# A change to a kernel

A Trainium2 kernel in raw Bass. Each change is traced through the code before it is run; then its result is given, and at the end why.

## The inputs

From the reference program:

~~~python
D_MODEL = 1024
BATCH = 1
SEQ = 256
DEPTH = 2
DEC_BATCH = 8
DEC_SEQ = 1
PAST_LEN = 2048
PAGE_SIZE = 128
N_MIXERS = 2
N_RWKV = (DEPTH + 1) // 2
N_MLA = DEPTH // 2
RW_HEAD = 64
RW_HEADS = D_MODEL // RW_HEAD
RW_DECAY_LORA = 64
RW_AAA_LORA = 64
RW_MV_LORA = 32
RW_GATE_LORA = 128
RW_GN_EPS = 64e-5
MLA_HEADS = 16
MLA_Q_LORA = 384
MLA_KV_LORA = 256
MLA_NOPE = 64
MLA_ROPE = 32
MLA_V = 64
MLA_SCALE = (MLA_NOPE + MLA_ROPE) ** -0.5
ROPE_THETA = 10000.0
Q_BLOCK = 128
PEER_HEADS = 8
PEER_N_KEYS = 128
PEER_N_EXPERTS = PEER_N_KEYS * PEER_N_KEYS
PEER_TOPK = 16
PEER_D_KEY = 256
PEER_BLOCK = 128
NORM_EPS = 1e-6
kernel_name = 'rwkv7_mla_peer_hybrid_step'
F32 = jnp.float32
~~~

The reference program's inputs, by name, type and shape:

~~~text
x_prompt: float32 [1, 256, 1024]
x_sample: float32 [8, 1, 1024]
cache_ckv: float32 [1, 160, 128, 256]
cache_kpe: float32 [1, 160, 128, 32]
page_table: int32 [8, 16]
state_wkv: float32 [1, 8, 16, 64, 64]
state_shift: float32 [1, 8, 1024]
norm_mix: float32 [2, 1024]
norm_ffn: float32 [2, 1024]
rw_mu: float32 [1, 6, 1024]
rw_w_in: float32 [1, 3, 1024, 1024]
rw_w0: float32 [1, 1024]
rw_w1: float32 [1, 1024, 64]
rw_w2: float32 [1, 64, 1024]
rw_a0: float32 [1, 1024]
rw_a1: float32 [1, 1024, 64]
rw_a2: float32 [1, 64, 1024]
rw_v0: float32 [0, 1024]
rw_v1: float32 [0, 1024, 32]
rw_v2: float32 [0, 32, 1024]
rw_g1: float32 [1, 1024, 128]
rw_g2: float32 [1, 128, 1024]
rw_k_k: float32 [1, 1024]
rw_k_a: float32 [1, 1024]
rw_r_k: float32 [1, 16, 64]
rw_ln_w: float32 [1, 1024]
rw_ln_b: float32 [1, 1024]
rw_w_out: float32 [1, 1024, 1024]
mla_w_in: float32 [1, 1024, 672]
mla_q_norm: float32 [1, 384]
mla_kv_norm: float32 [1, 256]
mla_w_qb: float32 [1, 384, 1536]
mla_w_kvb: float32 [1, 256, 2048]
mla_qn_nope: float32 [1, 64]
mla_qn_rope: float32 [1, 32]
mla_kn_nope: float32 [1, 64]
mla_kn_rope: float32 [1, 32]
mla_w_out: float32 [1, 1024, 1024]
peer_w_q: float32 [2, 1024, 2048]
peer_sub_keys: float32 [2, 2, 128, 128]
peer_u: float32 [2, 16384, 1024]
peer_v: float32 [2, 16384, 1024]
~~~

## The kernel

This version passes the check below. Parts that the changes do not touch are left out, as marked.

~~~python
from contextlib import ExitStack
import numpy as np
import concourse.bass as bass
from concourse import mybir
F32 = mybir.dt.float32
F32R = mybir.dt.float32r
F16 = mybir.dt.float16
I32 = mybir.dt.int32
U32 = mybir.dt.uint32
ALU = mybir.AluOpType
ACT = mybir.ActivationFunctionType
AX = mybir.AxisListType
P = 128
D = 1024
DC = D // P
NP_ = 256
NS = 8
T = NP_ + NS
HEADS = 16
CH = 64
NCH = NP_ // CH
QL, KVL, ROPE = 384, 256, 32
QC = QL // P
SCALE = (64 + 32) ** -0.5
EPS = 1e-6
GN_EPS = 64e-5
NPAGE = 16
PAGES = NS * NPAGE
POOL = (5 * PAGES + 3) // 4
NSLOT = 16
POOL_SLOTS = range(1, NSLOT - 1, 2)
# ... lines 32 to 50 left out
HALF = P // 2
# ... lines 52 to 120 left out
class Seen:
    def __init__(self, eng):
        self.eng, self.n = eng, {}
    def next(self, sem, k=1):
        v = self.n.get(id(sem), 0) + k
        self.n[id(sem)] = v
        self.eng.wait_ge(sem, v)
    def passed(self, sem, k):
        self.n[id(sem)] = self.n.get(id(sem), 0) + k
    def count(self, sem):
        return self.n.get(id(sem), 0)
def build(nc, x_t, shift_t, vecs, consts, wmasks, rope, wstream, sub_keys, mla_w, page_table, cache_t, cache_n,
          state, y_out, ckv_out, kpe_out, wkv_p_out, shift_out, wkv_s_out):
    ctx = ExitStack()
    with ctx:
        def sb(name, cols, dt=F32):
            return ctx.enter_context(nc.sbuf_tensor(name, [P, cols], dt))
        def sem(name):
            return ctx.enter_context(nc.semaphore(name))
# ... lines 140 to 145 left out
        ARENA = KEY_AT + OHT * P // 2 + 5 * T // 2 + 2 * T
        XN_AT = HID - DC * T
        FIXED = XN_AT - 3 * T - 4 * P
        STAGE_AT = ARENA - NSTAGE
        arena = sb("arena", ARENA)
# ... lines 151 to 161 left out
        ps = ctx.enter_context(nc.psum_tensor("ps", [P, 8, 512], F32))
# ... lines 163 to 166 left out
        def C(name, n=P):
            if name in SCOL:
                return stage[:, SCOL[name]:SCOL[name] + n]
            return cst[:, CCOL[name]:CCOL[name] + n]
# ... lines 171 to 177 left out
        top, end = [0], [STAGE_AT]
        def A(cols, *dims):
            if top[0] < HID and top[0] + cols > FIXED:
                top[0] = HID
            a = arena[:, top[0]:top[0] + cols]
            top[0] += cols
            assert top[0] <= end[0], top[0]
            if len(dims) == 2:
                return a.rearrange("p (a b) -> p a b", b=dims[1])
            if len(dims) == 3:
                return a.rearrange("p (a b c) -> p a b c", b=dims[1], c=dims[2])
            return a
        N3 = DC * T
# ... lines 191 to 223 left out
        top[0] = rw_top
# ... lines 225 to 230 left out
        top[0] = rw_top
# ... lines 232 to 242 left out
        top[0] = 0
        H = arena[:, 0:HID].rearrange("p (n t) -> p n t", n=P)
        def halves(name, cols, at):
            assert at + cols <= ARENA
            return nc.alloc_sbuf_tensor_at(name, [P, cols], F32R, offset=arena_at + 4 * at)
# ... lines 248 to 255 left out
        PASSES = ((0, 0), (0, 1), (1, 0))
# ... lines 257 to 265 left out
        top[0], end[0] = LEAD_U * T, ARENA
        idx = A(3 * T, 3, T)
        rest = A(T)
        S = A(2 * 16 * P, 2, 16, P)
# ... lines 270 to 287 left out
        top[0] = OH_AT
# ... lines 289 to 301 left out
        sels = A(3 * TOPK, 3, TOPK)[0:SR]
        selx = A(3 * P)[0:SR].rearrange("p (j h k) -> p j h k", j=3, h=PH)
        smaxs = A(1)[0:SR]
        assert top[0] <= KEY_AT
# ... lines 306 to 331 stand in the diff
        qrz = A(NS * HEADS, NS, HEADS)
        prodn = A(DC * NS, DC, NS)
        prodr = A(4 * NS, 4, NS)
# ... lines 335 to 353 stand in the diff
        consts_in = sem("consts_in")
        more_in = sem("more_in")
        slot_in = [sem(f"slot_in{i}") for i in range(RING)]
        tile_used = sem("tile_used")
        bank_free = [sem(f"bank_free{i}") for i in range(8)]
        for_act = sem("for_act")
        for_dve = sem("for_dve")
        dve_step = sem("dve_step")
        act_step = sem("act_step")
        sq_ready = sem("sq_ready")
        rsq_in = sem("rsq_in")
        rsq_out = sem("rsq_out")
# ... lines 366 to 424 left out
        pr_exp = sem("pr_exp")
# ... lines 426 to 432 left out
        qm_ready = sem("qm_ready")
        neg_ready = sem("neg_ready")
        p_ready = sem("p_ready")
        pt_ready = sem("pt_ready")
        o_ready = sem("o_ready")
        oT_copied = sem("oT_copied")
        qs_ready = sem("qs_ready")
        qp_ready = sem("qp_ready")
        page_in = [sem(f"page_in{i}") for i in range(4)]
        page_used = sem("page_used")
        sqp_ready = sem("sqp_ready")
        sqp_used = sem("sqp_used")
        m1_ready = sem("m1_ready")
        dg_ready = sem("dg_ready")
        pr_in = sem("pr_in")
        natp_in = [sem(f"natp_in{i}") for i in range(NSLOT)]
        ukhi_ready = sem("ukhi_ready")
        uk_ready = sem("uk_ready")
        pghi_ready = sem("pghi_ready")
        pg_ready = sem("pg_ready")
# ... lines 453 to 459 stand in the diff
            phys = eng.value_load(ptab[0:1, bass.ds(at, 1)], min_val=0, max_val=POOL - 1)
            eng.dma_start(dst, stream[bass.ds(phys, 1), :, :].rearrange("o p n -> (o p) n")).then_inc(signal, 16)
        @block.sync
        def _(sp):
# ... lines 464 to 485 left out
            def experts(first):
                for half in range(2):
                    n, at = first + HALF * half, first + P * half
# ... lines 489 to 491 left out
                for half in range(2):
                    n, at = first + P + HALF * half, first + P * half
# ... lines 494 to 503 left out
        def _(pool):
# ... lines 505 to 518 left out
            def own(ins):
                steps[0] += 1
                ins.then_inc(st_step, 1)
                pool.wait_ge(st_step, steps[0])
# ... lines 523 to 554 left out
            pool.dma_start(scr_y.rearrange("b (h v) -> (b h) v", h=HEADS), y_smp).then_inc(ysm_out, 16)
# ... lines 556 to 561 left out
            pool.dma_start(arena[:, 0:2 * 2 * D + DC * KVL], mla_w).then_inc(mla_in, 16)
            pool.dma_start(cs.rearrange("p a b -> p (a b)"), rope.rearrange("p a b -> p (a b)")).then_inc(mla_in, 16)
            pool.dma_start(stage, consts[:, NCONST:]).then_inc(mla_in, 16)
            pool.dma_start(skb, sub_keys).then_inc(skb_in, 16)
            pool.wait_ge(kp_ready, 1)
# ... lines 567 to 584 stand in the diff
            pool.wait_ge(wkv_sent, 16)
            pool.wait_ge(lat_sent, 32)
            pool.wait_ge(y_sent, 16)
        @block.tensor
        def _(pe):
            w = Seen(pe)
            taken = [0] * 8
            def take(b, n=1):
                if taken[b]:
                    pe.wait_ge(bank_free[b], taken[b])
                taken[b] += n
# ... lines 596 to 598 left out
            def mm(out, lhsT, rhs, start=True, stop=True, **kw):
                return nc.tensor.matmul(out, lhsT, rhs, start=start, stop=stop, **kw)
# ... lines 601 to 610 left out
            def head_spread(rs):
                w.next(root_ready)
                for c in range(DC):
                    take(c)
                    mm(ps[:, c, 0:T], C("of_head", D)[0:HEADS, c * P:(c + 1) * P], rs).then_inc(for_dve, 1)
# ... lines 616 to 632 left out
            def turn(out, src, rows=P):
                return nc.tensor.transpose(out, src, C("ident")[0:rows, 0:rows])
            def peer(layer):
# ... lines 636 to 639 left out
                for g in range(16 + 1):
# ... lines 641 to 646 left out
                    if g >= 1:
# ... lines 648 to 653 left out
                        last.then_inc(for_act, 1)
# ... lines 655 to 658 left out
                last.then_inc(for_act, 1)
# ... lines 660 to 742 left out
            for name, src, rows in [("w2", lw, 64), ("a2", la, 64), ("g2", lg, 128)]:
                w.next(lora_ready)
                wt = tile(TILES[name])
                for o in range(DC):
                    take(o % 4)
                    last = mm(ps[:, o % 4, 0:T], wt[0:rows, o, :], src[0:rows, :])
                    last.then_inc(tile_used if o == DC - 1 else for_act, 1)
# ... lines 750 to 758 left out
            def sample_rows(js):
                w.next(smp_ready)
                for j in js:
                    for half in range(2):
# ... lines 763 to 766 left out
                        last.then_inc(for_act, 1)
# ... lines 768 to 776 left out
            def chunk_products(c):
# ... lines 778 to 781 left out
                last.then_inc(for_act, 1)
# ... lines 783 to 798 left out
            def begin(x):
# ... lines 800 to 806 left out
                last.then_inc(for_act, 1)
# ... lines 808 to 814 left out
                last.then_inc(for_act, 1)
# ... lines 816 to 822 left out
            def level_z(x, lev):
# ... lines 824 to 830 left out
                last.then_inc(for_act, 1)
            def level_x(x, lev):
# ... lines 833 to 844 left out
                last.then_inc(for_act, 1)
            def solve(x):
# ... lines 847 to 852 left out
                last.then_inc(for_act, 1)
            def chunk_maps(x):
# ... lines 855 to 860 left out
                for j in range(2):
                    at = lambda part: slice(part * P + j * CH, part * P + (j + 1) * CH)
# ... lines 863 to 894 left out
            for cc in range(1, NCH):
                w.next(state_ready)
                cols = slice(cc * 64, cc * 64 + 64)
                for kind in range(2):
                    for h in range(2):
                        b = 2 * kind + h
                        take(b)
                        pr = slice(64 * h, 64 * h + 64)
# ... lines 903 to 935 left out
            mm(ps[:, 2, 0:T], C("bd32"), sqb[:, 5, :]).then_inc(for_dve, 1)
            w.next(lat_ready)
            take(3)
            mm(ps[:, 3, 0:T], C("rot"), kp).then_inc(for_dve, 1)
            project(TILES["qb"], 12, cq, kc=QC)
            for o in range(DC):
# ... lines 942 to 944 left out
                last.then_inc(for_act, 1)
            for j in range(2):
                for half in range(2):
# ... lines 948 to 952 left out
                    last.then_inc(for_act, 1)
            for _ in range(2):
                w.next(stat_ready)
                head_roots(sqb, rs_mla)
            w.next(stat_ready)
            group_sums(sqb, 4, C("bd32"))
            w.next(heads_ready)
            for i in range(4):
# ... lines 961 to 999 stand in the diff
                for c in range(DC):
                    o = cc * P + c * 16
                    last = mm(ps[:, 0, o:o + 16], w_ukT[:, c, cc * P:(cc + 1) * P],
# ... lines 1003 to 1005 left out
            for h in range(HEADS):
                o = ps[:, 1, h * NS:(h + 1) * NS]
                mm(o, C(f"half{h % 2}"), prodn[:, h // 2, :], True, False)
# ... lines 1009 to 1061 stand in the diff
                for r in range(NS):
                    last = mm(ps[:, 2, c * P + r * HEADS:c * P + (r + 1) * HEADS], acc_row[:, r, c * P:(c + 1) * P], fold)
            last.then_inc(for_dve, 1)
            w.next(acc_ready)
            take(4)
            take(5)
            for h in range(HEADS):
                pr = slice(64 * (h % 2), 64 * (h % 2) + 64)
# ... lines 1070 to 1078 left out
        def _(dve):
# ... lines 1080 to 1082 left out
            def own(ins):
                steps[0] += 1
                ins.then_inc(dve_step, 1)
                dve.wait_ge(dve_step, steps[0])
            def tell(*sems):
                for s in sems:
                    dve.sem_inc(s, 1)
            def tt(out, a, b, op):
                return v.tensor_tensor(out, a, b, op)
            def root(x):
                v.reciprocal(x, x).then_inc(rsq_in, 1)
                w.next(rsq_out)
# ... lines 1095 to 1172 left out
            def gates(pace):
                for i in range(2):
# ... lines 1175 to 1177 left out
                    tt(best, best, smax[:, i].broadcast_to([P, PH, TOPK]), ALU.subtract).then_inc(gate_in, 1)
# ... lines 1179 to 1184 left out
                tt(ts16s, ts16s, smaxs.broadcast_to([SR, TOPK]), ALU.subtract).then_inc(gate_in, 1)
# ... lines 1186 to 1195 left out
                def take(i, k):
                    return v.tensor_reduce(sel[:, i, k, :], eqs[k].rearrange("p h (a b) -> p (h a) b", a=TOPK), AX.X,
                                           ALU.add)
                for i in range(2):
# ... lines 1200 to 1215 left out
                    tt(sel[:, i, 2, :].rearrange("p (h k) -> p h k", h=PH), best,
                       sums.broadcast_to([P, PH, TOPK]), ALU.mult).then_inc(sel_ready, 1)
# ... lines 1218 to 1233 left out
                tt(selx, sels.unsqueeze(2).broadcast_to(wide),
                   C("head_of", PH)[0:SR].unsqueeze(1).unsqueeze(3).broadcast_to(wide), ALU.mult).then_inc(sel_ready, 1)
                w.next(sel_ready)
            def peer(layer):
                row_norm(f"norm_ffn{layer}")
                w.next(xhi_ready)
                tt(x_lo[:, :], xnbuf, x_hi[:, :].bitcast(F32), ALU.subtract).then_inc(xlo_ready, 1)
# ... lines 1241 to 1245 left out
                def lower(e, it=0):
                    dve.wait_ge(hi_ready, it * 15 + (lo0 + e + 1))
                    n = u0 + e
                    tt(lower_of(n), slot(n).rearrange("p c m -> p (c m)"), upper_of(e).bitcast(F32),
                       ALU.subtract).then_inc(lo_ready, 1)
# ... lines 1251 to 1340 left out
            def sample_sums(c):
                qd = c // 2
                if c % 2 == 0:
                    w.next(st_kk)
                    v.tensor_reduce(skk, st_tmp, AX.X, ALU.add).then_inc(st_sum, 1)
                else:
                    w.next(st_rr)
                    v.tensor_reduce(y_smp[:, 16 * qd:16 * qd + 16], st_tmp, AX.X, ALU.add).then_inc(st_done, 1)
# ... lines 1349 to 1467 left out
            for cc in range(1, NCH):
                cols = slice(cc * 64, cc * 64 + 64)
                for h in range(2):
                    w.next(for_dve)
                    pr = slice(64 * h, 64 * h + 64)
# ... lines 1473 to 1475 left out
                for h in range(2):
                    pr = slice(64 * h, 64 * h + 64)
                    own(tt(Pst[pr], ps[pr, 2 + h, :].rearrange("p (c v) -> p c v", c=DC), Hk[pr, :, cc, :], ALU.add))
                    tell(bank_free[2 + h])
                tt(Pst, Pst, lamb(cc), ALU.mult).then_inc(state_ready, 1)
# ... lines 1481 to 1515 left out
            for x, gain in ((qn, "qn_nope"), (kn, "kn_nope")):
                tt(sqb, x, x, ALU.mult).then_inc(stat_ready, 1)
                head_roots(rs_mla, lambda rs, a: v.tensor_scalar(rs, a, 1.0 / 64, EPS, ALU.mult, ALU.add),
                           lambda c, a: v.scalar_tensor_tensor(x[:, c, :], x[:, c, :], V(gain), a, ALU.mult, ALU.mult))
            tt(sqb[:, 0:4, :], qr, qr, ALU.mult).then_inc(stat_ready, 1)
# ... lines 1521 to 1526 left out
            own(tt(qr, qr, both(cs[:, 0, :]), ALU.mult))
            own(tt(qr, qr, sqb[:, 0:4, :], ALU.add))
            tell(heads_ready)
            def masked_query(h):
                s = h % 2
                v.tensor_scalar(qm[s][:, 0, :], qn[:, h // 2, 0:NP_], C(f"half{h % 2}", 1), None, ALU.mult)
# ... lines 1533 to 1558 stand in the diff
            for h in range(2):
                v.tensor_scalar(qgm[:, :, h, :], qs, V("kn_nope"), C(f"half{h}", 1), ALU.mult, ALU.mult)
            for m in range(4):
                last = v.tensor_scalar(qrz.rearrange("p b (g m) -> p m g b", m=4)[:, m], rs_, C(f"quar{m}", 1), None,
# ... lines 1563 to 1570 left out
            own(v.tensor_scalar(small[:, 3, :].rearrange("p (b h) -> p h b", h=HEADS),
                                ps[:, 1, 0:P].rearrange("p (h b) -> p h b", h=HEADS), SCALE, None, ALU.mult))
            tell(bank_free[0], bank_free[1], qp_ready)
            w.next(ukhi_ready)
# ... lines 1575 to 1640 stand in the diff
            tell(bank_free[2])
            new = ckv[:, :, NP_:T].unsqueeze(3).broadcast_to([P, 2, NS, HEADS])
            for c in range(2):
                own(tt(cnew[:, c], new[:, c], bh(3), ALU.mult))
                own(tt(accT[:, c], accT[:, c], cnew[:, c], ALU.add))
# ... lines 1646 to 1648 left out
            for h in range(2):
                pr = slice(64 * h, 64 * h + 64)
# ... lines 1651 to 1657 left out
        def _(act):
            w = Seen(act)
            steps = [0]
            def own(ins):
                steps[0] += 1
                ins.then_inc(act_step, 1)
                act.wait_ge(act_step, steps[0])
            def fn(out, in_, func=ACT.Copy, **kw):
                return nc.scalar.activation(out, in_, func, **kw)
            def tell(*sems):
                for s in sems:
                    act.sem_inc(s, 1)
            def row_norm():
                fn(xnbuf, xbuf[:, :], ACT.Square).then_inc(sq_ready, 1)
                root(rsb[:, 0:T])
            def root(x):
                w.next(rsq_in)
                fn(x, x, ACT.Sqrt).then_inc(rsq_out, 1)
            def peer(layer):
# ... lines 1677 to 1740 left out
                for n in range(LEAD_U):
                    if n == EXP_AT:
                        for i in range(2):
                            w.next(gate_in)
                            fn(ts16[:, i], ts16[:, i], ACT.Exp).then_inc(gate_exp, 1)
                        w.next(gate_in)
                        fn(ts16s, ts16s, ACT.Exp).then_inc(gate_exp, 1)
# ... lines 1748 to 1778 left out
            def sample_rows(js):
                for j in js:
                    for half in range(2):
                        b = 4 + (2 * j + half) % 4
                        at = (j % 2) * D + half * 512
# ... lines 1784 to 1816 left out
            fn(smp[:, 5, :, :], ld_t[:, :, NP_:T], ACT.Exp).then_inc(smp_decay, 1)
# ... lines 1818 to 1820 left out
            fn(Bb, cum[1], ACT.Exp, scale=-1.0).then_inc(e_ready, 1)
# ... lines 1822 to 1828 left out
            def chunk_rows(x):
                w.next(for_act)
                rows = ps[:, 0, :].rearrange("p (i j h n) -> p i j h n", i=2, j=2, h=2)
# ... lines 1832 to 1879 left out
            fn(sqb[:, 5, :], kp, ACT.Square).then_inc(sq_ready, 1)
# ... lines 1881 to 1889 left out
            for j in range(2):
                for half in range(2):
                    w.next(for_act)
                    own(fn(vr[:, j, half * 512:(half + 1) * 512], ps[:, 2 * j + half, :]))
                    tell(bank_free[2 * j + half])
            tell(proj_copied)
# ... lines 1896 to 1914 stand in the diff
                    own(fn(o_t[:, half * 4:half * 4 + 4, j * P:(j + 1) * P],
# ... lines 1916 to 1954 stand in the diff
    from concourse.bass_utils import run_bass_kernel_spmd as _run
    f = {k: np.asarray(a) for k, a in inputs.items()}
    con = np.ascontiguousarray
    def chunks(x):
# ... lines 1959 to 2005 left out
    w_uk, w_uv = kvb[:, :, :64].reshape(KVL, D), kvb[:, :, 64:].reshape(KVL, D)
# ... lines 2007 to 2010 left out
    cache_t = con(np.concatenate([ckv_pool.transpose(0, 2, 1).reshape(POOL, 2, P, P).transpose(0, 2, 1, 3),
# ... lines 2012 to 2039 left out
~~~

## The check

Each version is built for the chip and then run in the instruction-level simulator with its race detector on. The run must end, and the outputs must be finite and agree with the reference within bounds. A version can fail by a data race, a semaphore race, a deadlock, NaN or inf, wrong values, a read of memory that it has not written, or a refusal by the build. The simulator fills memory that was never written with NaN and refuses most reads of bytes that still belong to an earlier tile.

## Change 1, to the kernel above

~~~diff
--- before.py
+++ after.py
@@ -306,26 +306,29 @@
         top[0], end[0] = 0, STAGE_AT
         w_uk = A(2 * D, 2, D)
         w_uv = A(2 * D, 2, D)
+        ukT_at = top[0]
         w_ukT = A(DC * KVL, DC, KVL)
         cs = A(2 * T, 2, T)
         cq = A(3 * T, 3, T)
         ckv = A(2 * T, 2, T)
         kp = A(T)
-        qn_at = top[0]
         qn = A(N3, DC, T)
-        kn_at = top[0]
         kn = A(N3, DC, T)
         qr = A(4 * T, 4, T)
+        sqb_at = top[0]
         sqb = A(N3, DC, T)
         rs8 = A(N3, DC, T)
-        vr_at = top[0]
         vr = A(2 * D, 2, D)
+        o_at = top[0]
         o_t = A(N3, DC, T)
         qm = [A(512, 2, 256) for _ in range(2)]
-        Sm = [A(384) for _ in range(2)]
-        PTs = [A(384) for _ in range(2)]
+        flat_of = lambda x: x.rearrange("p a b -> p (a b)")
+        Sm = [flat_of(cq)[:, i * 384:(i + 1) * 384] for i in range(2)]
+        PTs = flat_of(cs)[:, 0:384]
         mxl = [A(8) for _ in range(2)]
-        o_row = A(2 * D, 2, D)
+        o_row = w_uk
+        cpT = [A(384, 3, P) for _ in range(4)]
+        sqp = [A(D) for _ in range(2)]
         rs_mla = A(T)[0:HEADS]
         qgm = A(DC * 2 * NS, DC, 2, NS)
         qp = A(2 * NS * HEADS, 2, NS, HEADS)
@@ -335,19 +338,16 @@
         NPG = PAGES * HEADS
         SN = A(2 * NPG, PAGES, 2 * HEADS)
         SS = A(NPG, PAGES, HEADS)
-        sqp = [o_row[:, j, :] for j in range(2)]
         small = A(10 * P, 10, P)
-        cpT = [x.rearrange("p (a b) -> p a b", a=3) for x in Sm + PTs]
         accT = A(2 * P, 2, NS, HEADS)
         cnew = A(2 * P, 2, NS, HEADS)
         PRf = rs8.rearrange("p c t -> p (c t)")
         acc_row = SS.rearrange("p g h -> p (g h)").rearrange("p (r n) -> p r n", r=NS)
         fold = small[:, 7, 0:HEADS]
         PR = rs8.rearrange("p c t -> p (c t)")[:, 0:NPG].rearrange("p (g h) -> p g h", h=HEADS)
-        cpN = [a[:, i * KVL:(i + 1) * KVL] for a in (sqb.rearrange("p c t -> p (c t)"),
-                                                     w_ukT.rearrange("p c n -> p (c n)")) for i in range(8)]
-        uk_hi, uk_lo = halves("uk_hi", 2 * D, vr_at), halves("uk_lo", 2 * D, kn_at)
-        pg_hi, pg_lo = halves("pg_hi", 4 * KVL, qn_at), halves("pg_lo", 4 * KVL, qn_at + 4 * KVL)
+        cpN = [flat_of(x)[:, i * KVL:(i + 1) * KVL] for x in (qn, kn) for i in range(8)]
+        uk_hi, uk_lo = halves("uk_hi", 2 * D, sqb_at), halves("uk_lo", 2 * D, ukT_at)
+        pg_hi, pg_lo = halves("pg_hi", 4 * KVL, o_at), halves("pg_lo", 4 * KVL, o_at + 4 * KVL)
         uk_half = [a[:, :].rearrange("p (c n) -> p c n", c=2) for a in (uk_hi, uk_lo)]
         pg_half = [a[:, :].rearrange("p (g c n) -> p g c n", g=4, c=2) for a in (pg_hi, pg_lo)]
         ptab = ctx.enter_context(nc.sbuf_tensor("ptab", [1, PAGES], I32))
@@ -453,7 +453,16 @@
         natp_used = sem("natp_used")
         acc_ready = sem("acc_ready")
         rows_ready = sem("rows_ready")
+        head_s = sem("head_s")
+        head_t = sem("head_t")
+        head_o = sem("head_o")
+        keys_made = sem("keys_made")
+        chain_made = sem("chain_made")
+        sum_ready = sem("sum_ready")
+        fold_made = sem("fold_made")
         oall_ready = sem("oall_ready")
+        of_req = lambda x, q: x[:, q * NPAGE:(q + 1) * NPAGE, :]
+        sm = lambda i, q: small[:, i, q * HEADS:(q + 1) * HEADS]
         block = ctx.enter_context(nc.Block())
         marks = {}
         def page(eng, stream, at, dst, signal):
@@ -567,18 +576,24 @@
             pool.dma_start(ckv_out, ckv).then_inc(lat_sent, 16)
             pool.dma_start(kpe_out, kp[0:ROPE, :]).then_inc(lat_sent, 16)
             pool.wait_ge(qp_ready, 1)
-            for n in range(4):
-                page(pool, cache_t, n, cpT[n].rearrange("p a b -> p (a b)"), page_in[n])
-            with pool.Fori(1, PAGES // 4) as it:
-                for n in range(4):
-                    pool.wait_ge(page_used, it * 4 + (n - 3))
-                    page(pool, cache_t, it * 4 + n, cpT[n].rearrange("p a b -> p (a b)"), page_in[n])
-            for n in POOL_SLOTS:
-                page(pool, cache_n, n, cpN[n], natp_in[n])
-            with pool.Fori(1, PAGES // NSLOT) as it:
-                for n in POOL_SLOTS:
-                    pool.wait_ge(natp_used, it * NSLOT + (n + 1 - NSLOT))
-                    page(pool, cache_n, it * NSLOT + n, cpN[n], natp_in[n])
+            def page_keys(n):
+                if n >= 4:
+                    pool.wait_ge(page_used, n - 3)
+                page(pool, cache_t, n, cpT[n % 4].rearrange("p a b -> p (a b)"), page_in[n % 4])
+            def page_rows(n):
+                if n >= NSLOT:
+                    pool.wait_ge(natp_used, n + 1 - NSLOT)
+                page(pool, cache_n, n, cpN[n % NSLOT], natp_in[n % NSLOT])
+            for n in range(20):
+                page_keys(n)
+            pool.wait_ge(o_ready, 1)
+            for n in range(8):
+                page_rows(n)
+            for n in range(20, PAGES):
+                page_keys(n)
+                page_rows(n - 12)
+            for n in range(PAGES - 12, PAGES):
+                page_rows(n)
             pool.wait_ge(x_added, 4)
             pool.dma_start(y_out, xbuf[:, :]).then_inc(y_sent, 16)
             pool.wait_ge(shift_sent, 16)
@@ -961,39 +976,6 @@
                 take(i)
                 mm(ps[:, i, 0:T], C("rot"), qr[:, i, :]).then_inc(for_dve, 1)
             w.next(heads_ready)
-            for i in range(HEADS + 1):
-                if i < HEADS:
-                    s, c = i % 2, i // 2
-                    w.next(qm_ready)
-                    take(s)
-                    for j in range(2):
-                        o = ps[:, s, j * P:j * P + (j + 1) * P]
-                        mm(o, qm[s][:, 0, j * P:(j + 1) * P], kn[:, c, 0:(j + 1) * P], True, False)
-                        last = mm(o, qm[s][:, 1, j * P:(j + 1) * P], kp[:, 0:(j + 1) * P], False, True)
-                    last.then_inc(for_dve, 1)
-                if i >= 1:
-                    h = i - 1
-                    s = h % 2
-                    w.next(p_ready)
-                    take(2 + s)
-                    for k in range(3):
-                        last = turn(ps[:, 2 + s, k * P:(k + 1) * P], Sm[s][:, k * P:(k + 1) * P])
-                    last.then_inc(for_act, 1)
-                    w.next(pt_ready)
-                    take(4 + s)
-                    hv = slice(h * 64, h * 64 + 64)
-                    mm(ps[:, 4 + s, 0:64], PTs[s][:, 0:P], vr[:, 0, hv])
-                    mm(ps[:, 4 + s, 64:128], PTs[s][:, P:2 * P], vr[:, 0, hv], True, False)
-                    mm(ps[:, 4 + s, 64:128], PTs[s][:, 2 * P:3 * P], vr[:, 1, hv], False, True).then_inc(for_dve, 1)
-            w.next(o_ready)
-            for j in range(2):
-                for half in range(2):
-                    b = 2 * j + half
-                    take(b)
-                    for c in range(4):
-                        cc = half * 4 + c
-                        last = turn(ps[:, b, c * P:(c + 1) * P], o_row[:, j, cc * P:(cc + 1) * P])
-                    last.then_inc(for_act, 1)
             w.next(qs_ready)
             take(0)
             for cc in range(2):
@@ -1009,53 +991,104 @@
                 last = mm(o, C(f"quar{h % 4}"), prodr[:, h // 4, :], False, True)
             last.then_inc(for_dve, 1)
             w.next(qp_ready)
-            base = list(taken)
-            marks["pages"] = base
+            def head_scores(h):
+                s, c = h % 2, h // 2
+                w.next(qm_ready)
+                take(6)
+                for j in range(2):
+                    o = ps[:, 6, j * P:j * P + (j + 1) * P]
+                    mm(o, qm[s][:, 0, j * P:(j + 1) * P], kn[:, c, 0:(j + 1) * P], True, False)
+                    last = mm(o, qm[s][:, 1, j * P:(j + 1) * P], kp[:, 0:(j + 1) * P], False, True)
+                last.then_inc(head_s, 1)
+            def head_turns(h):
+                w.next(p_ready)
+                take(7)
+                for k in range(3):
+                    last = turn(ps[:, 7, k * P:(k + 1) * P], Sm[h % 2][:, k * P:(k + 1) * P])
+                last.then_inc(head_t, 1)
+            def head_values(h):
+                w.next(pt_ready)
+                hv = slice(h * 64, h * 64 + 64)
+                mm(ps[:, 7, 384:448], PTs[:, 0:P], vr[:, 0, hv])
+                mm(ps[:, 7, 448:512], PTs[:, P:2 * P], vr[:, 0, hv], True, False)
+                mm(ps[:, 7, 448:512], PTs[:, 2 * P:3 * P], vr[:, 1, hv], False, True).then_inc(head_o, 1)
+            def half_keys(n, half):
+                for c in range(2):
+                    for m, (i, j) in enumerate(PASSES):
+                        last = mm(ps[:, 2 * (n % 2) + half, :], pg_half[i][:, n % 4, c, :],
+                                  uk_half[j][:, c, half * 512:(half + 1) * 512], c + m == 0, c == 1 and m == 2)
+                return last
+            def page_scores(n):
+                req, b = n // NPAGE, 4 + n % 2
+                take(b)
+                for c in range(2):
+                    mm(ps[:, b, 0:16], cpT[n % 4][:, c, :], qp[:, c, req, :], c == 0, c == 1)
+                mm(ps[:, b, 16:32], cpT[n % 4][:, 2, :], qrz[:, req, :]).then_inc(page_used, 1)
+            def turn_max(q):
+                w.next(m1_ready)
+                take(6)
+                turn(ps[0:HEADS, 6, 0:P], sm(0, q)).then_inc(chain_made, 1)
+            def spread_max(q):
+                w.next(dg_ready)
+                mm(ps[:, 6, P:P + HEADS], C("ones")[0:HEADS, :], small[0:HEADS, 2, 0:HEADS]).then_inc(chain_made, 1)
+            def prob_sums(q):
+                w.next(sum_ready)
+                mm(ps[:, 6, 2 * P:2 * P + HEADS], C("ones"), sm(5, q)).then_inc(chain_made, 1)
+            def page_values(q, k):
+                n = q * NPAGE + k
+                if k == 0:
+                    w.next(pr_exp)
+                    take(7)
+                pe.wait_ge(natp_in[n % NSLOT], 16 * (n // NSLOT + 1))
+                gr = slice(32 * (k % 4), 32 * (k % 4) + 32)
+                mm(ps[gr, 7, 0:KVL], PRf[:, n * HEADS:(n + 2) * HEADS], cpN[n % NSLOT],
+                   k < 4, k >= NPAGE - 4, tile_position=(0, 32 * (k % 4))).then_inc(natp_used, 1)
             w.next(uk_ready)
             for b in (1, 3):
                 pe.wait_ge(bank_free[b], taken[b])
-            with pe.Fori(0, PAGES // 4) as it:
-                for n in range(4):
-                    pg = cpT[n]
-                    b = 2 * (n % 2)
-                    pe.wait_ge(page_in[n], it * 16 + 16)
-                    pe.wait_ge(pg_ready, it * 4 + (n + 1))
-                    pe.wait_ge(bank_free[b], it * 2 + (base[b] + n // 2))
-                    for half in range(2):
-                        for c in range(2):
-                            for m, (i, j) in enumerate(PASSES):
-                                last = mm(ps[:, b + half, :], pg_half[i][:, n, c, :],
-                                          uk_half[j][:, c, half * 512:(half + 1) * 512], c + m == 0, c == 1 and m == 2)
-                    last.then_inc(for_act, 1)
-                    sbk = 4 + n % 2
-                    pe.wait_ge(bank_free[sbk], it * 2 + (base[sbk] + n // 2))
-                    req = it // 4
-                    for c in range(2):
-                        mm(ps[:, sbk, 0:16], pg[:, c, :], qp[:, c, bass.ds(req, 1), :].rearrange("p o h -> p (o h)"),
-                           c == 0, c == 1)
-                    mm(ps[:, sbk, 16:32], pg[:, 2, :], qrz[:, bass.ds(req, 1), :].rearrange("p o h -> p (o h)")
-                       ).then_inc(page_used, 1)
-            for b in (0, 2, 4, 5):
-                taken[b] += PAGES // 2
-            w.next(m1_ready)
-            take(6)
-            turn(ps[:, 6, 0:P], small[:, 0, :]).then_inc(for_dve, 1)
-            w.next(dg_ready)
-            take(7)
-            mm(ps[:, 7, 0:P], C("ones"), small[:, 2, :]).then_inc(for_dve, 1)
-            w.next(dg_ready)
-            take(6)
-            mm(ps[:, 6, 0:P], C("ones"), small[:, 5, :]).then_inc(for_dve, 1)
-            marks["rows"] = list(taken)
             for n in range(PAGES):
                 req, p = n // NPAGE, n % NPAGE
-                r = req % 2
-                if p == 0:
-                    take(r)
-                pe.wait_ge(natp_in[n % NSLOT], 16 * (n // NSLOT + 1))
-                gr = slice(32 * (p % 4), 32 * (p % 4) + 32)
-                mm(ps[gr, r, 0:KVL], PRf[:, n * HEADS:(n + 2) * HEADS], cpN[n % NSLOT],
-                   p < 4, p >= NPAGE - 4, tile_position=(0, 32 * (p % 4))).then_inc(natp_used, 1)
+                q = req - 1
+                pe.wait_ge(page_in[n % 4], 16 * (n // 4 + 1))
+                pe.wait_ge(pg_ready, n + 1)
+                take(2 * (n % 2))
+                half_keys(n, 0)
+                if 1 <= n <= HEADS:
+                    head_turns(n - 1)
+                if q >= 0:
+                    if p == 2:
+                        turn_max(q)
+                    if p == 4:
+                        spread_max(q)
+                    if p == 7:
+                        prob_sums(q)
+                if q >= 1 and p < 7 and req < NS:
+                    page_values(q - 1, p + 9)
+                if q >= 0 and p >= 7:
+                    if req < NS - 1:
+                        page_values(q, p - 7)
+                    elif p < 15:
+                        page_values(q, 2 * (p - 7))
+                        page_values(q, 2 * (p - 7) + 1)
+                half_keys(n, 1).then_inc(keys_made, 1)
+                if n < HEADS:
+                    head_scores(n)
+                page_scores(n)
+                if 1 <= n <= HEADS:
+                    head_values(n - 1)
+            turn_max(NS - 1)
+            for j in range(2):
+                for half in range(2):
+                    b = 2 * j + half
+                    take(b)
+                    for c in range(4):
+                        cc = half * 4 + c
+                        last = turn(ps[:, b, c * P:(c + 1) * P], o_row[:, j, cc * P:(cc + 1) * P])
+                    last.then_inc(for_act, 1)
+            spread_max(NS - 1)
+            for k in range(NPAGE):
+                page_values(NS - 1, k)
+            prob_sums(NS - 1)
             w.next(rows_ready)
             take(2)
             for c in range(2):
@@ -1533,26 +1566,7 @@
                 v.tensor_scalar(qm[s][:, 1, :], qr[:, h // 4, 0:NP_], C(f"quar{h % 4}", 1), None, ALU.mult
                                 ).then_inc(qm_ready, 1)
             masked_query(0)
-            for i in range(HEADS + 1):
-                if i < HEADS:
-                    if i + 1 < HEADS:
-                        masked_query(i + 1)
-                    s = i % 2
-                    w.next(for_dve)
-                    own(v.scalar_tensor_tensor(Sm[s], ps[:, s, 0:3 * P], SCALE, C("amask", 3 * P), ALU.mult, ALU.add))
-                    tell(bank_free[s])
-                    v.tensor_reduce(mxl[s][:, 0:1], Sm[s][:, 0:P], AX.X, ALU.max)
-                    own(v.tensor_reduce(mxl[s][:, 1:2], Sm[s][:, P:3 * P], AX.X, ALU.max))
-                    v.tensor_scalar(mxl[s][:, 2:4], mxl[s][:, 0:2], -1.0, None, ALU.mult).then_inc(neg_ready, 1)
-                if i >= 1:
-                    h, s = i - 1, (i - 1) % 2
-                    w.next(for_dve)
-                    own(v.reciprocal(mxl[s][:, 6:8], mxl[s][:, 4:6]))
-                    for j in range(2):
-                        own(v.tensor_scalar(o_row[:, j, h * 64:(h + 1) * 64], ps[:, 4 + s, j * 64:(j + 1) * 64],
-                                            mxl[s][:, 6 + j:7 + j], None, ALU.mult))
-                    tell(bank_free[4 + s])
-            tell(o_ready)
+            v.memset(rs8.rearrange("p c t -> p (c t)"), 0.0)
             qs, ks, rs_, kps = qn[:, :, NP_:T], kn[:, :, NP_:T], qr[:, :, NP_:T], kp[:, NP_:T]
             tt(prodn, qs, ks, ALU.mult)
             tt(prodr, rs_, kps.unsqueeze(1).broadcast_to([P, 4, NS]), ALU.mult)
@@ -1575,66 +1589,111 @@
             own(tt(uk_half[1], w_uk, uk_half[0].bitcast(F32), ALU.subtract))
             tell(uk_ready)
             dve.sem_inc(sqp_used, 2)
-            base = marks["pages"]
-            def page_lower(n, it=0):
-                dve.wait_ge(pghi_ready, it * 4 + (n + 1))
+            def page_lower(n):
+                dve.wait_ge(pghi_ready, n + 1)
                 tt(pg_half[1][:, n % 4], cpT[n % 4][:, 0:2, :], pg_half[0][:, n % 4].bitcast(F32), ALU.subtract
                    ).then_inc(pg_ready, 1)
-            def page_sums(n, it):
-                b = 2 * (n % 2)
-                at = it * 4 + n
-                dve.wait_ge(bank_free[b], it * 2 + (base[b] + n // 2 + 1))
-                v.tensor_reduce(SS[:, bass.ds(at, 1), :].rearrange("p o h -> p (o h)"),
-                                sqp[n % 2].rearrange("p (h d) -> p h d", h=HEADS), AX.X, ALU.add).then_inc(sqp_used, 1)
-                dve.wait_ge(page_used, it * 4 + (n + 1))
-                v.tensor_copy(SN[:, bass.ds(at, 1), :].rearrange("p o h -> p (o h)"), ps[:, 4 + n % 2, 0:32]
-                              ).then_inc(bank_free[4 + n % 2], 1)
+            def page_sums(n):
+                w.next(sqp_ready)
+                own(v.tensor_reduce(SS[:, n, :], sqp[n % 2].rearrange("p (h d) -> p h d", h=HEADS), AX.X, ALU.add))
+                tell(sqp_used)
+                w.next(page_used)
+                own(v.tensor_copy(SN[:, n, :], ps[:, 4 + n % 2, 0:32]))
+                tell(bank_free[4 + n % 2])
+            def head_scores(h):
+                s = h % 2
+                w.next(head_s)
+                own(v.scalar_tensor_tensor(Sm[s], ps[:, 6, 0:3 * P], SCALE, C("amask", 3 * P), ALU.mult, ALU.add))
+                tell(bank_free[6])
+                v.tensor_reduce(mxl[s][:, 0:1], Sm[s][:, 0:P], AX.X, ALU.max)
+                own(v.tensor_reduce(mxl[s][:, 1:2], Sm[s][:, P:3 * P], AX.X, ALU.max))
+                v.tensor_scalar(mxl[s][:, 2:4], mxl[s][:, 0:2], -1.0, None, ALU.mult).then_inc(neg_ready, 1)
+            def head_values(h):
+                s = h % 2
+                w.next(head_o)
+                own(v.reciprocal(mxl[s][:, 6:8], mxl[s][:, 4:6]))
+                for j in range(2):
+                    own(v.tensor_scalar(o_row[:, j, h * 64:(h + 1) * 64], ps[:, 7, 384 + j * 64:384 + (j + 1) * 64],
+                                        mxl[s][:, 6 + j:7 + j], None, ALU.mult))
+                tell(bank_free[7])
+            def key_roots(q):
+                own(v.tensor_scalar(of_req(SS, q), of_req(SS, q), 1.0 / 64, EPS, ALU.mult, ALU.add))
+                v.reciprocal(of_req(SS, q), of_req(SS, q)).then_inc(rsq_in, 1)
+            def request_scores(q):
+                pr, sn = of_req(PR, q), of_req(SN, q)
+                w.next(rsq_out)
+                own(v.scalar_tensor_tensor(pr, sn[:, :, 0:16], SCALE, of_req(SS, q), ALU.mult, ALU.mult))
+                own(v.scalar_tensor_tensor(pr, sn[:, :, 16:32], SCALE, pr, ALU.mult, ALU.add))
+                own(v.tensor_reduce(sm(0, q), pr.rearrange("p g h -> p h g"), AX.X, ALU.max))
+                tell(m1_ready)
+            def spread_max(q):
+                w.next(chain_made)
+                own(v.tensor_reduce(small[0:HEADS, 1, 0:1], ps[0:HEADS, 6, 0:P], AX.X, ALU.max))
+                own(v.tensor_scalar(small[0:HEADS, 2, 0:HEADS], C("ident")[0:HEADS, 0:HEADS], small[0:HEADS, 1, 0:1], None,
+                                    ALU.mult))
+                tell(dg_ready)
+            def shift_scores(q):
+                pr = of_req(PR, q)
+                w.next(chain_made)
+                own(tt(sm(4, q), ps[:, 6, P:P + HEADS], sm(3, q), ALU.max))
+                tt(pr, pr, sm(4, q).unsqueeze(1).broadcast_to([P, NPAGE, HEADS]), ALU.subtract)
+                own(tt(sm(3, q), sm(3, q), sm(4, q), ALU.subtract))
+                tell(pr_in)
+            def prob_sums(q):
+                w.next(pr_exp)
+                own(v.tensor_reduce(sm(5, q), of_req(PR, q).rearrange("p g h -> p h g"), AX.X, ALU.add))
+                tell(sum_ready)
+            def inverse_sums(q):
+                w.next(chain_made)
+                own(tt(sm(6, q), ps[:, 6, 2 * P:2 * P + HEADS], sm(3, q), ALU.add))
+                tell(bank_free[6])
+                own(v.reciprocal(sm(6, q), sm(6, q)))
+            def request_rows(q):
+                dve.wait_ge(natp_used, NPAGE * (q + 1))
+                own(v.tensor_copy(acc_row[:, q, :], ps[:, 7, 0:KVL]))
+                tell(bank_free[7])
             page_lower(0)
             page_lower(1)
-            with dve.Fori(0, PAGES // 4 - 1) as it:
-                for n in range(4):
-                    page_lower(n + 2, it)
-                    page_sums(n, it)
-            for n in range(4):
-                if n < 2:
-                    page_lower(n + 2, PAGES // 4 - 1)
-                page_sums(n, PAGES // 4 - 1)
-            dve.wait_ge(bank_free[5], base[5] + PAGES // 2)
-            own(v.tensor_scalar(SS, SS, 1.0 / 64, EPS, ALU.mult, ALU.add))
-            root(SS)
-            own(v.scalar_tensor_tensor(PR, SN[:, :, 0:16], SCALE, SS, ALU.mult, ALU.mult))
-            own(v.scalar_tensor_tensor(PR, SN[:, :, 16:32], SCALE, PR, ALU.mult, ALU.add))
-            by_req = lambda x: x.rearrange("p (b g) h -> p b h g", b=NS)
+            for n in range(PAGES):
+                req, p = n // NPAGE, n % NPAGE
+                q = req - 1
+                if n + 2 < PAGES:
+                    page_lower(n + 2)
+                if n < HEADS:
+                    head_scores(n)
+                page_sums(n)
+                if 1 <= n <= HEADS:
+                    head_values(n - 1)
+                    if n == HEADS:
+                        tell(o_ready)
+                if n + 1 < HEADS:
+                    masked_query(n + 1)
+                if q >= 0:
+                    if p == 0:
+                        key_roots(q)
+                    if p == 1:
+                        request_scores(q)
+                    if p == 2:
+                        spread_max(q)
+                    if p == 4:
+                        shift_scores(q)
+                    if p == 6:
+                        prob_sums(q)
+                    if p == 7:
+                        inverse_sums(q)
+                if q >= 1 and p == 6:
+                    request_rows(q - 1)
+            key_roots(NS - 1)
+            request_rows(NS - 2)
+            request_scores(NS - 1)
+            spread_max(NS - 1)
+            shift_scores(NS - 1)
+            prob_sums(NS - 1)
+            inverse_sums(NS - 1)
+            request_rows(NS - 1)
+            v.tensor_tensor(fold, C("stack")[:, 0:HEADS], C("stack")[:, 32:32 + HEADS], ALU.add).then_inc(fold_made, 1)
             bh = lambda i: small[:, i, :].rearrange("p (b h) -> p b h", b=NS)
-            own(v.tensor_reduce(bh(0), by_req(PR), AX.X, ALU.max))
-            tell(m1_ready)
-            w.next(for_dve)
-            own(v.tensor_reduce(small[:, 1, 0:1], ps[:, 6, 0:P], AX.X, ALU.max))
-            own(v.tensor_scalar(small[:, 2, :], C("ident"), small[:, 1, 0:1], None, ALU.mult))
-            tell(bank_free[6], dg_ready)
-            w.next(for_dve)
-            own(tt(small[:, 4, :], ps[:, 7, 0:P], small[:, 3, :], ALU.max))
-            tell(bank_free[7])
-            PR4 = PR.rearrange("p (b g) h -> p b g h", b=NS)
-            tt(PR4, PR4, bh(4).unsqueeze(2).broadcast_to([P, NS, NPAGE, HEADS]), ALU.subtract)
-            own(tt(small[:, 3, :], small[:, 3, :], small[:, 4, :], ALU.subtract))
-            tell(pr_in)
-            w.next(pr_exp)
-            own(v.tensor_reduce(bh(5), by_req(PR), AX.X, ALU.add))
-            tell(dg_ready)
-            w.next(for_dve)
-            own(tt(small[:, 6, :], ps[:, 6, 0:P], small[:, 3, :], ALU.add))
-            tell(bank_free[6])
-            own(v.reciprocal(small[:, 6, :], small[:, 6, :]))
-            base = marks["rows"]
-            v.tensor_tensor(fold, C("stack")[:, 0:HEADS], C("stack")[:, 32:32 + HEADS], ALU.add)
-            with dve.Fori(0, NS // 2) as it:
-                for r in range(2):
-                    dve.wait_ge(natp_used, it * 32 + 16 * (r + 1))
-                    v.tensor_copy(acc_row[:, bass.ds(it * 2 + r, 1), :].rearrange("p o n -> p (o n)"), ps[:, r, 0:KVL]
-                                  ).then_inc(bank_free[r], 1)
-            for r in range(2):
-                dve.wait_ge(bank_free[r], base[r] + NS // 2)
+            w.next(fold_made)
             tell(rows_ready)
             w.next(for_dve)
             own(v.tensor_copy(accT.rearrange("p c b h -> p (c b h)"), ps[:, 2, 0:2 * P]))
@@ -1896,19 +1955,50 @@
             root(rs_mla)
             root(rs_mla)
             root(rs8[:, 0:4, :])
-            for i in range(HEADS + 1):
-                if i < HEADS:
-                    s = i % 2
-                    w.next(neg_ready)
-                    fn(Sm[s][:, 0:P], Sm[s][:, 0:P], ACT.Exp, bias=mxl[s][:, 2:3], accum_out=mxl[s][:, 4:5])
-                    own(fn(Sm[s][:, P:3 * P], Sm[s][:, P:3 * P], ACT.Exp, bias=mxl[s][:, 3:4],
-                           accum_out=mxl[s][:, 5:6]))
-                    tell(p_ready)
-                if i >= 1:
-                    s = (i - 1) % 2
-                    w.next(for_act)
-                    own(fn(PTs[s], ps[:, 2 + s, 0:3 * P]))
-                    tell(pt_ready, bank_free[2 + s])
+            w.next(qs_ready)
+            fn(uk_hi[:, :].rearrange("p (c n) -> p c n", c=2), w_uk).then_inc(ukhi_ready, 1)
+            def page_upper(n):
+                act.wait_ge(page_in[n % 4], 16 * (n // 4 + 1))
+                fn(pg_half[0][:, n % 4], cpT[n % 4][:, 0:2, :]).then_inc(pghi_ready, 1)
+            def squares(n):
+                b = 2 * (n % 2)
+                w.next(keys_made)
+                act.wait_ge(sqp_used, n + 1)
+                own(fn(sqp[n % 2].rearrange("p (a n) -> p a n", a=2), ps[:, b:b + 2, :], ACT.Square))
+                tell(sqp_ready, bank_free[b])
+            def head_probs(h):
+                s = h % 2
+                w.next(neg_ready)
+                fn(Sm[s][:, 0:P], Sm[s][:, 0:P], ACT.Exp, bias=mxl[s][:, 2:3], accum_out=mxl[s][:, 4:5])
+                own(fn(Sm[s][:, P:3 * P], Sm[s][:, P:3 * P], ACT.Exp, bias=mxl[s][:, 3:4],
+                       accum_out=mxl[s][:, 5:6]))
+                tell(p_ready)
+            def head_copy(h):
+                w.next(head_t)
+                own(fn(PTs, ps[:, 7, 0:3 * P]))
+                tell(pt_ready)
+            def request_probs(q):
+                w.next(pr_in)
+                fn(of_req(PR, q), of_req(PR, q), ACT.Exp)
+                fn(sm(3, q), sm(3, q), ACT.Exp).then_inc(pr_exp, 1)
+            page_upper(0)
+            page_upper(1)
+            for n in range(PAGES):
+                req, p = n // NPAGE, n % NPAGE
+                q = req - 1
+                if n + 2 < PAGES:
+                    page_upper(n + 2)
+                if 1 <= n <= HEADS:
+                    head_copy(n - 1)
+                if q >= 0:
+                    if p == 1:
+                        root(of_req(SS, q))
+                    if p == 5:
+                        request_probs(q)
+                squares(n)
+                if n < HEADS:
+                    head_probs(n)
+            root(of_req(SS, NS - 1))
             for j in range(2):
                 for half in range(2):
                     w.next(for_act)
@@ -1916,39 +2006,7 @@
                            ps[:, 2 * j + half, :].rearrange("p (c n) -> p c n", c=4)))
                     tell(bank_free[2 * j + half])
             tell(oT_copied)
-            w.next(qs_ready)
-            fn(uk_hi[:, :].rearrange("p (c n) -> p c n", c=2), w_uk).then_inc(ukhi_ready, 1)
-            fa = w.count(for_act)
-            def page_upper(n, it=0):
-                act.wait_ge(page_in[n % 4], it * 16 + 16 * (n // 4 + 1))
-                fn(pg_half[0][:, n % 4], cpT[n % 4][:, 0:2, :]).then_inc(pghi_ready, 1)
-            def squares(n, it):
-                b = 2 * (n % 2)
-                act.wait_ge(for_act, it * 4 + (fa + n + 1))
-                act.wait_ge(sqp_used, it * 4 + (n + 1))
-                fn(sqp[n % 2].rearrange("p (a n) -> p a n", a=2), ps[:, b:b + 2, :], ACT.Square
-                   ).then_inc(bank_free[b], 1)
-            page_upper(0)
-            page_upper(1)
-            with act.Fori(0, PAGES // 4 - 1) as it:
-                for n in range(4):
-                    page_upper(n + 2, it)
-                    squares(n, it)
-            for n in range(4):
-                if n < 2:
-                    page_upper(n + 2, PAGES // 4 - 1)
-                squares(n, PAGES // 4 - 1)
-            w.passed(for_act, PAGES)
-            for n in (n for n in range(NSLOT) if n not in POOL_SLOTS):
-                page(act, cache_n, n, cpN[n], natp_in[n])
-            root(SS)
-            w.next(pr_in)
-            fn(PR, PR, ACT.Exp)
-            fn(small[:, 3, :], small[:, 3, :], ACT.Exp).then_inc(pr_exp, 1)
-            with act.Fori(1, PAGES // NSLOT) as it:
-                for n in (n for n in range(NSLOT) if n not in POOL_SLOTS):
-                    act.wait_ge(natp_used, it * NSLOT + (n + 1 - NSLOT))
-                    page(act, cache_n, it * NSLOT + n, cpN[n], natp_in[n])
+            request_probs(NS - 1)
             peer(1)
 def kernel(**inputs):
     import concourse.bacc as _bacc
~~~

### Trace

1. Hunks in order.
 - Arena: `Sm` moves onto `cq`, `PTs` (now single) onto `cs`, `o_row` onto `w_uk`. `cpT` and `sqp` become their own tiles. `cpN` moves to `qn`/`kn`, `uk_hi` to `sqb`, `uk_lo` to `w_ukT`, `pg_hi`/`pg_lo` to `o_t`.
 - Semaphores `head_s`, `head_t`, `head_o`, `keys_made`, `chain_made`, `sum_ready`, `fold_made`, plus helpers `of_req` and `sm`.
 - Pool: unrolled page and row loads, `o_ready` waited once.
 - PE: the head loop and row loop merge into the page loop. Banks 0-3 hold keys, 4/5 scores, 6 head scores and the softmax chain, 7 turns and values.
 - DVE: `rs8` memset, per-head and per-request steps inside the page loop.
 - ACT: the same interleaving.

2. Sizes. T=264, N3=2112. `uk_hi` takes 2048 of the 2112 columns of `sqb`, and `uk_lo` takes exactly the 2048 of `w_ukT`. `pg_hi` plus `pg_lo` take 2048 of the 2112 of `o_t`. `Sm` uses 768 of 792 in `cq`, `PTs` 384 of 528 in `cs`, and `cpN` 8*256=2048 in each of `qn` and `kn`. All fit. The arena limit depends on values in left-out lines, so no total can be formed.

3. Is old data overwritten early? `o_row` over `w_uk`: DVE's last read is the `own(...)` writing `uk_half[1]`, and ACT's read precedes `ukhi_ready`, which DVE waits for. `o_row` writes come later. `uk_lo` over `w_ukT` follows DVE's wait for the qp products. `cpN` over `qn`/`kn`: Pool waits `o_ready`, told at n=16 after `head_values(15)`; that follows `head_o` for head 15, hence PE's last `kn` read. `o_t` is written after the final turns, behind all PE reads of `pg_half`. These are ordered.

4. Heads. At n=0 PE takes bank 6, writes scores and increments `head_s`. DVE reads, frees bank 6 and raises `neg_ready`; ACT raises `p_ready`. At n=1 PE takes bank 7, turns, and ACT copies to `PTs`. PE then writes columns 384-511 after `pt_ready`, and DVE reads and frees bank 7. With h=2, `Sm[0]` is rewritten only after `head_s` 3, which PE issues after the turns of head 0 at n=1. `masked_query(n+1)` writes the slot last read by `head_scores(n-1)`, already waited on. At n=16 only turns and values run. Counts match at 16 each.

5. Can Pool and PE block each other? `page_keys(n)` needs n-3 pages used. `page_rows(m)` needs m-15 rows used. PE at page n consumes row n-23 in steady state (n=23 gives row 0; n=38, p=6, gives row 15; n=39 gives row 16). Pool at index n+3 loads row n-9 and needs 24 fewer than n rows, satisfied once row n-25 is consumed. The first rows follow 20 key pages, enough for DVE at n=16, which needs `page_lower(18)`. In request 7 two rows go per page, up to row 111 at n=126, loaded by then. No cycle here.

6. The chain. For q=0: DVE `key_roots` at n=16, ACT root at 17, `request_scores` at 17, PE `turn_max` at 18, DVE `spread_max` at 18, PE `spread_max` at 20, DVE `shift_scores` at 20, ACT exp at 21, DVE `prob_sums` at 22, PE `prob_sums` at 23, DVE `inverse_sums` at 23. `chain_made` has one producer and one consumer in the same order, 24 in all. Each bank 6 use frees once. The transpose writes 16 partitions of bank 6 and is read on 16. Good.

7. Bank 7 for requests. `take(7)` at k=0 waits for `request_rows(q-1)`, which waits `natp_used` 16*q. The first four k values open four quadrants with start set, the rest accumulate. No conflict.

8. What does the stationary operand of `page_values` cover? `PRf[:, n * HEADS:(n + 2) * HEADS]` is 32 columns: page n and page n+1. For k=15 of request r, the second half is page 0 of request r+1. The old code read all this only after one exp over all of `PR`. Now requests are written at different times, so the extra read needs its own order.

9. Take r=0, k=15. In the PE loop this is req=2, q=1, p=6, n=38: `page_values(q - 1, p + 9)` reads PR columns 240:272, of which 256:272 belong to request 1. Writers of those columns: `request_scores(1)` at DVE n=33, `shift_scores(1)` at DVE n=36 (`tt(pr, pr, ...)`), and `request_probs(1)` at ACT n=37.

10. Which waits has PE passed before that read?
 - `pg_ready` 39: DVE issues `page_lower(38)` at the top of iteration 36, before `shift_scores(1)` in the same iteration.
 - `take(0)` for n=38: ACT `squares(36)`, before ACT's iteration 37 and its exp.
 - `take(5)` at n=37: DVE `page_sums(35)`.
 - `page_in` and `natp_in`: Pool loads, gated by `page_used` and `natp_used`, which PE increments, and before that by `o_ready`, which DVE told at n=16.
 - `pr_exp` for request 1 is taken at k=0, n=39; `sum_ready` likewise at n=39.
 So PE is ordered after `request_scores(1)`, but not after the subtract or the exp.

11. Is the opposite order enforced? DVE's subtract waits `chain_made` from PE `spread_max` at n=36, which precedes the n=38 read. ACT's exp waits only `pr_in`. DVE's `natp_used` wait of 16 comes at n=38, after `shift_scores(1)`. Nothing orders the read against either write, in either direction. The same recurs for q=2 to 6. At q=7, DVE runs `request_rows(NS - 2)` before `request_scores(NS - 1)`, so that case closes.

12. Does the value matter? Those columns land in partitions 16-31 of a quadrant, and `fold` takes `stack` columns 0:16 and 32:48. The contents of `stack` are left out, but the old code also put a neighbour page there. The memset keeps columns past 2048 finite. Values likely survive; the unordered access does not.

13. Weighing. Layout, slots, counts and deadlock checks close. The one open place is PE's 32-column read of `PRf` at k=15 against DVE's subtract and ACT's exp on the next request's first page. It is missing order on every schedule, though about two pages of slack may separate the accesses in time. The forecast is a data race in SBUF on `PR`.

Verdict before the run: it fails with a data race (chance of passing: 23 in 100).

### Result

The version failed with a data race.

~~~text
RaceCondition: Single-core race (core 0)
WRITE(arena) without proper synchronization with prior op READ(arena) which is PE instruction #10171, but this WRITE is only synchronized with PE instructions through #10148.
Prior Instruction I-14342 :  PE Matmult wait:S[natp_in15]>=16 out=[dt.float32@ps_set+396800:[[4096, 32], [1, 256]]] in=[dt.float32@arena_set+12160:[[45092, 128], [1, 256]], dt.float32@arena_set+15888:[[45092, 128], [1, 32]]] start_tensor_calc=False stop_tensor_calc=True tile_size=(128, 32) tile_position=(0, 96)  update:S[natp_used]++1
Current Instruction I-24969 : DVE TensorTensor wait:S[dve_step]>=501 out=[dt.float32@arena_set+15904:[[45092, 128], [1, 256]]] in=[dt.float32@arena_set+15904:[[45092, 128], [1, 256]], dt.float32@arena_set+40464:[[45092, 128], [0, 16], [1, 16]]] op=AluOpType.subtract 
~~~

## Trying a fix

Steps 8 to 11 found it: the PE read at 15888, `natp_in15`, 32 columns, is row page 15; the DVE subtract at 15904 is `shift_scores(1)`. The repair must make that subtract, and through `pr_in` the exp, wait for `natp_used` 16*q.

~~~diff
--- before.py
+++ after.py
@@ -1635,4 +1635,6 @@
             def shift_scores(q):
                 pr = of_req(PR, q)
+                if q:
+                    dve.wait_ge(natp_used, NPAGE * q)
                 w.next(chain_made)
                 own(tt(sm(4, q), ps[:, 6, P:P + HEADS], sm(3, q), ALU.max))
~~~

Every previous-request read now precedes the subtract, and `pr_in` carries that order to ACT. The new risk is deadlock: DVE stops at p=4 until PE reaches p=6. PE needs `page_lower` of p=6, `page_sums` of p=3 and `squares` of p=4, all issued without the subtract. At the tail `request_rows(NS - 2)` already takes the same count. A second, hidden race remains possible. Chance of passing: 85 in 100.

The patched version passed the check.

The pass confirms that the added `natp_used` wait closes the race and brings no deadlock; the patched version was not run on a chip. It cures the fault for the check, but DVE now holds at p=4 until the PE has finished the k=15 row of the previous request at its own p=6, which gives up that overlap. "The repair must make that subtract" wait is too strong: a 16-column operand at k=15 could avoid the shared columns (not run).

## Why change 1 failed

The deciding rule is the message's: a write needs synchronization with the prior read of the same bytes, whether or not the read value is used. In the kernel before the change, PE rows began after one `pr_exp`, raised when the exp over all of `PR` was done, so the neighbour's page was no longer being written. There too the upper half multiplied a neighbour's page, so `fold` likely discards those output rows. Old or new scores there are finite.

On a chip. Only the checker objects to this; by the code and the pages no harm to the result on a chip follows (not run).

The trace in hindsight. The forecast was right, and steps 8 to 11 decided it. Step 13's "about two pages of slack" was hedged; the message has the PE read as the prior access. The first run settles the DVE pair and does not report the ACT exp pair; the patched version orders both, since the exp follows `pr_in`. Step 12 leaned on left-out `stack` contents, and step 3's `w_ukT` order partly on left-out lines.

To carry over. When a whole-buffer step is split into per-request steps, check every operand wider than its own item: the extra columns at the last item belong to the next request, and the read must be ordered against every write to them, or avoid them by a pad or a narrower operand, even if the result is discarded.
